# A change to a kernel

A Trainium2 kernel in raw Bass for eight cores. Each change is traced through the code before it is run; then its result is given, and at the end why.

## The inputs

From the reference program:

~~~python
D_MODEL = 1024
BATCH = 8
SEQ = 2048
DEPTH = 1
HEAD_DIM = 64
DIL_CONFIGS = ((128, 1), (512, 4), (2048, 16))
DIL_HEADS = 8
DIL_WIDTH = DIL_HEADS * HEAD_DIM
DIL_BLOCK = 64
NA_HEADS = 8
NA_WIDTH = NA_HEADS * HEAD_DIM
NA_ROWS_MAX = 8
NA_COLS = 16
GRID_W = 64
MEM_LEN = 256
MEM_HEADS = 4
MEM_HEAD_DIM = 128
MEM_WIDTH = MEM_HEADS * MEM_HEAD_DIM
ROPE_THETA = 500000.0
ROPE_DIM = HEAD_DIM // 4
N_BRANCH = 3
BRANCH_WIDTH = 512
EPS = 1e-6
NEG = -1e30
kernel_name = 'hybrid_dilated_neighbourhood_memory_block'
def setup_inputs(seed: int = 0) -> dict:
    key = jax.random.key(seed)
    ks = jax.random.split(key, 14)
    f32 = jnp.float32
    n_in = int(sum(_in_sizes()))
    def nrm(k, shape, scale):
        return jax.random.normal(k, shape, f32) * scale
    return {
        'x': nrm(ks[0], (BATCH, SEQ, D_MODEL), 1.0),
        'mem': nrm(ks[1], (BATCH, MEM_LEN, D_MODEL), 1.0),
        'pre_norm': 1.0 + nrm(ks[2], (DEPTH, D_MODEL), 0.05),
        'w_in': nrm(ks[3], (DEPTH, D_MODEL, n_in), D_MODEL ** -0.5),
        'merge_bias': nrm(ks[4], (DEPTH, N_BRANCH, D_MODEL), 0.1),
        'na_rpb': nrm(ks[5], (DEPTH, NA_HEADS, 2 * NA_ROWS_MAX - 1, 2 * NA_COLS - 1), 0.1),
        'mem_norm': 1.0 + nrm(ks[6], (DEPTH, D_MODEL), 0.05),
        'w_mem_kv': nrm(ks[7], (DEPTH, D_MODEL, 2 * MEM_WIDTH), D_MODEL ** -0.5),
        'w_branch_a': nrm(ks[8], (DEPTH, BRANCH_WIDTH, D_MODEL), BRANCH_WIDTH ** -0.5),
        'w_branch_b': nrm(ks[9], (DEPTH, BRANCH_WIDTH, D_MODEL), BRANCH_WIDTH ** -0.5),
        'w_branch_c': nrm(ks[10], (DEPTH, BRANCH_WIDTH, D_MODEL), BRANCH_WIDTH ** -0.5),
        'w_out': nrm(ks[11], (DEPTH, D_MODEL, D_MODEL), D_MODEL ** -0.5),
        'post_norm': 1.0 + nrm(ks[12], (DEPTH, D_MODEL), 0.05),
    }
~~~

## The kernel

This version passes the check below. Parts that the changes do not touch are left out, as marked.

~~~python
import numpy as np
import ml_dtypes
import concourse.bass as bass
import concourse.mybir as mybir
from concourse.bass_utils import run_bass_kernel_spmd
F32 = mybir.dt.float32
BF16 = mybir.dt.bfloat16
AF = mybir.ActivationFunctionType
ALU = mybir.AluOpType
S = 2048
D = 1024
NIN = 11264
DILS = (1, 4, 16)
OFF_B = 4608
# ... lines 15 to 22 left out
NW = 8
NX = 8
NXO = 6
# ... lines 26 to 31 stand in the diff
DENSE = (4, 5, 6, 7)
MPAIR = ((4, 5), (6, 7), (2, 3), (0, 1))
# ... lines 34 to 61 left out
def band_steps(g):
    dil = DILS[g]
    L = S // dil
    nb = L // 128
# ... lines 66 to 75 left out
    for r in range(dil):
        for j0 in range(0, nb, 2):
            st = []
            for j in (j0, j0 + 1):
# ... lines 80 to 82 left out
                q0 = r * L + lo
# ... lines 84 to 91 left out
class Once:
# ... lines 93 to 95 left out
    def wait_ge(self, sem, value):
        if value > self.passed.get(id(sem), 0):
            self.engine.wait_ge(sem, value)
            self.passed[id(sem)] = value
class Plan:
    def __init__(self):
        self.jobs = []
# ... lines 103 to 109 stand in the diff
        self.idx = {}
        self.issued = 0
        self.free = list(range(NW))
        self.freed = {s: ("dg", 0) for s in range(NW)}
        self.uses = {s: 0 for s in range(NW)}
# ... lines 115 to 121 stand in the diff
        self.qk_ready = {}
        self.qk_free = {}
        self.nd_free = (0, 0)
    def count(self, what, by=1):
        self.n[what] = self.n.get(what, 0) + by
        return self.n[what]
    def now(self, what):
        return self.n.get(what, 0)
    def add(self, kind, **at):
        at["kind"] = kind
        self.jobs.append(at)
        return at
    def turn(self, what, n):
        v = self.ring.get(what, 0)
        self.ring[what] = v + 1
        return v % n
    def later(self, slots, f):
        self.waiting.append([slots, f])
# ... lines 140 to 144 left out
    def bank(self, hold=False):
        while True:
            b = DENSE[self.bank_ring % len(DENSE)]
            self.bank_ring += 1
            if b not in self.held:
                break
        if hold:
            self.held.add(b)
        return b
    def allow(self, limit, after=None):
        self.limit = limit
        self.issue(after)
    def issue(self, after=None):
# ... lines 158 to 164 left out
    def weights(self, name):
        j = self.idx[name]
        assert j < self.issued, (name, j, self.issued)
        return dict(spec=j, slot=self.slot[j], loaded=self.loaded[j])
# ... lines 169 to 173 left out
def build():
    nc = bass.Bass("TRN2", target_bir_lowering=False)
    def din(name, shape, dt=F32):
        return nc.dram_tensor(name, list(shape), dt, kind="ExternalInput").ap()
# ... lines 178 to 184 left out
    g_mem = din("g_mem", [128, D])
# ... lines 186 to 194 left out
    def sb(name, shape, dt):
        return nc.sbuf_tensor(name, list(shape), dt).__enter__()
# ... lines 197 to 206 left out
    twos = sb("twos", [128, 128], BF16)
# ... lines 208 to 212 left out
    pt = sb("pt", [128, NPB, 1024], BF16)
    ps = [pt[:, i, :].rearrange("p (h x) -> p h x", h=2) for i in range(NPB)]
    maskA = sb("maskA", [128, 2, 512], BF16)
# ... lines 216 to 251 stand in the diff
    sqd = [at(32768 + 2048 * i, 2048, BF16) for i in range(2)]
    stat2 = stat[:, :, :].rearrange("p a b -> p (a b)")
    def sem(name):
        return nc.semaphore(name).__enter__()
    c_sem = {k: sem("d_" + k) for k in ("ident", "mb", "gpre", "rope0", "rope1", "gmem", "mask", "gpost")}
    s_set = sem("consts_set")
    s_x = [sem("x_loaded%d" % i) for i in range(NX)]
    s_w = [sem("w_loaded%d" % i) for i in range(NW)]
# ... lines 260 to 266 stand in the diff
        "x_squared", "x_root", "x_rstd", "x_normed", "x_transposed", "hT_by_act", "hT_by_dve"))
    S_ = {k: sem(k) for k in ("dg", "aev", "dev", "pa", "sc", "exp", "mask", "pv", "ae", "de", "arec", "frec", "rm",
                              "rot", "eb", "mg", "mb", "sig", "tt", "uu", "y")}
    s_dg, s_aev, s_dev, s_pa = S_["dg"], S_["aev"], S_["dev"], S_["pa"]
    s_sc, s_exp, s_mask, s_pv = S_["sc"], S_["exp"], S_["mask"], S_["pv"]
    s_ae, s_de, s_arec, s_frec, s_rm, s_rot, s_eb = (S_[k] for k in ("ae", "de", "arec", "frec", "rm", "rot", "eb"))
    s_mg, s_mb, s_sig, s_tt, s_uu, s_y = (S_[k] for k in ("mg", "mb", "sig", "tt", "uu", "y"))
    s_o, s_ss, s_ors, s_ord, s_on, s_fin = (sem(k) for k in (
        "o_done", "o_squared", "o_root", "o_rstd", "o_scaled", "o_final"))
    s_fx = [sem("fx_loaded%d" % i) for i in range(NXO)]
    s_out = [sem("out_stored%d" % i) for i in range(NON)]
    P = Plan()
    def spec(name, ap, nch):
        P.idx[name] = len(P.specs)
        P.specs.append((ap, nch))
    def spec_in(name, c0):
        spec(name, w_in[:, c0:c0 + 256], 8)
    for hf in range(2):
# ... lines 285 to 292 stand in the diff
    spec_in("B0k", OFF_B + 512)
    spec("KM1", w_mem[:, 256:512], 8)
# ... lines 295 to 305 left out
    for nh in range(2):
# ... lines 307 to 311 left out
    for nh in range(2):
        for i in range(2):
            spec("WO%d%d" % (nh, i), w_out[512 * i:512 * i + 512, 512 * nh:512 * nh + 512], 4)
# ... lines 315 to 328 stand in the diff
            if u == 0:
                st["j"] = group_start("v", wname, True, slot=slot, kp=kp, tok=[])
            j = st["j"]
# ... lines 332 to 341 left out
    def v_halves(pi, kp):
        hf, g = pi // 3, AORD[pi // 3][pi % 3]
        dil = DILS[g]
        nbt = S // dil // 128
        st = {}
# ... lines 347 to 353 left out
    def v_group(pi, kp):
        l = v_halves(pi, kp)
        return lambda: (l[0](), l[1]())
    def vB_group(hf, kp):
        st = {}
        l = [v_half("B%dv" % hf, hf, kp, u, (128 * (2 * kp + u), 1), (0, 16), kp == 7, st) for u in range(2)]
        return lambda: (l[0](), l[1]())
    def qk_group(w, which, tb):
        if w < 12:
            hf, g, jj = subs[w]
            wname, dil = "A%d%d%s" % (hf, g, "qk"[which]), DILS[g]
# ... lines 365 to 371 stand in the diff
            P.add("ev", j=j)
            if jj == 1 and tb == 3:
                P.release(wname)
        return f
    rot_of = [None, None]
# ... lines 377 to 385 stand in the diff
        return r
    def rope_chain(w, which, d1=2, d2=3):
# ... lines 388 to 394 left out
    def qk_groups(w, which):
        l = [qk_group(w, which, tb) for tb in range(4)]
        if w < 12:
            l[3] = both(l[3], rope_chain(w, which))
        return l
    def km_chunk(hp):
        def f():
            j = group_start("km", "KM%d" % hp, hp=hp)
            P.add("mm", j=j, u=0, tiles=None)
            group_done(j, aev=True)
            P.n["km%d" % hp] = j["aev"]
            P.n["mem_dg"] = j["dg"]
            P.add("ev", j=j)
            P.release("KM%d" % hp)
        return f
    def vm_chunk(mt):
        def f():
            j = group_start("vm", "VM0", mt=mt, w2=P.weights("VM1"))
            P.add("mm", j=j, u=0, tiles=None)
            group_done(j, aev=True)
            P.n["vm"] = j["aev"]
            P.n["mem_dg"] = j["dg"]
            P.add("ev", j=j)
            if mt == 1:
                P.release("VM0")
                P.release("VM1")
        return f
    def gate_chunk(kind, jp, tb):
        wname = "G%s%d" % (kind, jp // 2)
        def f():
# ... lines 425 to 431 stand in the diff
                j["pa"] = P.n["z_pa%d" % tb] = P.count("pa")
                j["za"] = P.now("za%d" % jp)
                P.gt_free[j["i"]] = (j["dev"], j["pa"])
# ... lines 435 to 443 left out
    def cq_chunk(h, tb):
        wname = "CQ%d" % (h // 2)
# ... lines 446 to 462 left out
    def bias_piece(pair, n):
        k = P.count("eb")
        P.add("bias", pair=pair, w0=NP * (n // 2), w1=(NP, NE)[n // 2], h=n % 2, i=(k - 1) % 2, use=(k + 1) // 2,
              mask=P.now("mask_of%d" % (pair - 2)))
        bias_load()
    def a_final(hf, jj):
# ... lines 469 to 471 left out
        P.later(1, lambda: P.add("arec", j=r))
        def prods():
# ... lines 474 to 481 stand in the diff
            pend_pv.pop(0)()
    def step(**a_):
        j = dict(n=P.count("sc"), ip=P.turn("p", NPB), **a_)
        j["pfree"] = P.p_free[j["ip"]]
        return j
    def att_items(w):
        hf, g, jj = subs[w]
# ... lines 489 to 491 left out
        dil = DILS[g]
        steps, blocks, mi = band_steps(g)
        segs_of = {}
        for si, st in enumerate(steps):
# ... lines 496 to 499 left out
        for bi, lst in segs_of.items():
            for (si, ti) in lst:
                tgt = si
                if bi > 0 and si == max(v_[0] for v_ in segs_of[bi - 1]) and dil == 1:
                    tgt = si + 1
                pv_steps[tgt].append((bi, si, ti))
# ... lines 506 to 514 stand in the diff
                j["mask"] = P.count("mask")
                P.add("mask", j=j)
            return mask
# ... lines 518 to 551 left out
    def run_window(w, dense):
        s_part, pv_part, nslots, n_pv = att_items(w)
        done = 0
        for n in range(nslots):
            drain_pv(1)
            mask = s_part(n)
# ... lines 558 to 570 left out
    vh = [v_halves(0, kp) for kp in range(8)]
    late = []
    def evict_later(f):
        def g():
            n = len(P.jobs)
            f()
# ... lines 577 to 630 stand in the diff
            for n in range(4):
                dense.insert(2 * n + 6, lambda n=n: bias_piece(0, n))
        run_window(w, dense)
# ... lines 634 to 649 stand in the diff
        def prod():
# ... lines 651 to 659 stand in the diff
        items = []
# ... lines 661 to 668 stand in the diff
                    P.add("maskB", j=j)
                def pv():
                    n = P.count("pv")
                    tiles = {t // 2 for (t, _, _, _, _) in st}
                    P.add("pvB", j=j, si=si, last=si == len(steps) - 1, hf=hf, jj=jj, nd=P.nd_free, pv=n,
                          need_v=max(P.v_ready[hf, t] for t in tiles))
# ... lines 675 to 680 left out
    def c_item(h, tb):
        def item():
            i = (4 * h + tb) % 4
            j = step(h=h, i=i, need=max(qc_ready[i], P.now("km%d" % (h // 2))))
            qc_free[i] = j["n"]
# ... lines 686 to 709 stand in the diff
            for n, item in enumerate(items):
                drain_pv(1)
                mask, pv = item()
# ... lines 713 to 716 left out
                goal = (n + 1) * len(dense) // len(items)
                while done < goal:
# ... lines 719 to 725 stand in the diff
                n = 0
                for b in range(3):
                    n = P.count("mg")
# ... lines 729 to 742 stand in the diff
                        P.release("WB%d" % b, "mb")
                    P.tick()
                P.add("msum", nch=4 * nh + nc4, tb=tb, n=n // 3)
    for k in ("pv", "pa", "ae", "de"):
        end[k] = P.now(k)
    wo = [[P.weights("WO%d%d" % (nh, i)) for i in range(2)] for nh in range(2)]
    def tensor_program(nc_):
        pe = Once(nc_.tensor)
        e = nc_.tensor
        def weights(w):
# ... lines 753 to 758 stand in the diff
                pe.wait_ge(s_htd, (t0 + n) // 2)
        for a in P.jobs:
            kind = a["kind"]
            if kind == "xtrans":
                tt = a["tt"]
                pe.wait_ge(c_sem["ident"], 16)
# ... lines 765 to 771 left out
                m.then_inc(s_tr, 1)
# ... lines 773 to 780 stand in the diff
                    tokens_ready(*a["tiles"])
# ... lines 782 to 798 left out
                elif g == "vm":
                    mt = j["mt"]
# ... lines 801 to 812 left out
            elif kind == "score":
                j = a["j"]
                pe.wait_ge(s_hta, 9)
# ... lines 816 to 827 stand in the diff
                pe.wait_ge(s_mask, a["need_m"])
                pe.wait_ge(s_ae, a["nd"][0])
                pe.wait_ge(s_de, a["nd"][1])
                pe.wait_ge(s_set, 2)
                vA, jj = vAs[a["vslot"]], a["jj"]
# ... lines 833 to 838 left out
                m.then_inc(s_pv, 1)
            elif kind == "scoreB":
# ... lines 841 to 853 stand in the diff
                pe.wait_ge(s_aev, a["need_v"])
                pe.wait_ge(s_mask, j["mask"])
                pe.wait_ge(s_ae, a["nd"][0])
                pe.wait_ge(s_de, a["nd"][1])
                st = j["st"]
# ... lines 859 to 865 left out
                m.then_inc(s_pv, 1)
            elif kind == "scoreC":
                j = a["j"]
                pe.wait_ge(s_exp, j["n"] - 1)
                pe.wait_ge(s_aev, j["need"])
                for mt in range(2):
                    m = e.matmul(bank(SB + mt), lhsT=kmT[:, j["h"], mt * 128:(mt + 1) * 128], rhs=qcs[j["i"]],
                                 start=True, stop=True)
# ... lines 874 to 896 stand in the diff
                    pe.wait_ge(s_ae, end["ae"])
                    pe.wait_ge(s_de, end["de"])
# ... lines 899 to 908 left out
                if a["wb"]:
                    wb = weights(a["wb"])
                else:
                    pe.wait_ge(s_wb, 48)
                    wb = wbs[b]
# ... lines 914 to 917 left out
        for tt in range(16):
# ... lines 919 to 932 left out
        b0 = MPAIR[tt % 4][0]
        return psall[:, b0 * 512:(b0 + 2) * 512]
    def scalar_program(nc_):
# ... lines 936 to 939 left out
        for a in P.jobs:
# ... lines 941 to 952 left out
            elif kind == "xtrans" and a["tt"] % 2 == 0:
                tt = a["tt"]
                dst = hT[:, :, tt * 128:(tt + 1) * 128] if tt < 16 else memT[:, :, (tt - 16) * 128:(tt - 15) * 128]
                act.wait_ge(s_tr, tt + 1)
                e.activation(out=dst, in_=bank(SB).bitcast(BF16).rearrange("p (c t) -> p c t", c=8),
                             func=AF.Copy).then_inc(s_hta, 1)
            elif kind == "ev":
# ... lines 960 to 962 left out
                if g == "v":
                    act.wait_ge(s_pv, j["vfree"])
                    e.activation(out=vAs[j["slot"]][:, 2 * j["kp"]:2 * j["kp"] + 2, :],
# ... lines 966 to 974 stand in the diff
                        nm = 512 // dil
                        dst = dst.rearrange("p (r m) -> p r m", r=dil)[:, :, tb * nm:(tb + 1) * nm]
                        o = o.rearrange("p (m r) -> p r m", r=dil)
                    e.activation(out=dst, in_=o, func=AF.Copy).then_inc(s_aev, 1)
                elif g == "km":
                    e.activation(out=kmT[:, 2 * j["hp"]:2 * j["hp"] + 2, :], in_=o.rearrange("p (u n) -> p u n", u=2),
                                 func=AF.Copy).then_inc(s_aev, 1)
                elif g == "vm":
                    e.activation(out=vm[:, j["mt"], :], in_=o, func=AF.Copy).then_inc(s_aev, 1)
                elif g in ("gateA", "gateB", "gateC"):
                    act.wait_ge(s_dev, j["free"][0])
                    act.wait_ge(s_pa, j["free"][1])
                    act.wait_ge(s_rot, 24)
                    e.activation(out=gts[j["i"]], in_=o, func=AF.Tanh, scale=0.5).then_inc(s_aev, 1)
# ... lines 989 to 1001 left out
            elif kind == "acc" and a["j"]["first"]:
                r = a["j"]
                act.wait_ge(s_norm, 18)
                act.wait_ge(s_pv, r["pv"])
                act.wait_ge(s_pa, r["acc_pa"])
                for acc, bk in ((accn, NB), (accd, DB)):
                    av, bv = block_views(acc, bk, r)
                    e.activation(out=av, in_=bv, func=AF.Copy).then_inc(s_ae, 1)
            elif kind == "bias":
                act.wait_ge(s_rp[a["i"]], 16 * a["use"])
                act.wait_ge(s_rot, 24)
                act.wait_ge(s_mask, a["mask"])
# ... lines 1014 to 1016 left out
            elif kind == "fin":
                r = a["j"]
# ... lines 1019 to 1025 stand in the diff
                act.wait_ge(s_mg, n)
                if n > 4:
# ... lines 1028 to 1031 left out
        for tt in range(16):
# ... lines 1033 to 1044 left out
        bi, b0, bw, dil, jj = r["bi"], r["b0"], r["bw"], r["dil"], r["jj"]
# ... lines 1046 to 1051 left out
    def vector_program(nc_):
# ... lines 1053 to 1056 left out
        for a in P.jobs:
# ... lines 1058 to 1101 left out
                dve.wait_ge(c_sem["mask"], 16)
# ... lines 1103 to 1118 left out
            elif kind == "maskB":
                j = a["j"]
                pair = j["pair"]
                dve.wait_ge(s_exp, j["n"])
                dve.wait_ge(s_eb, 4 * pair + 4)
# ... lines 1124 to 1126 left out
                m.then_inc(s_mask, 1)
            elif kind == "fin":
                r = a["j"]
                dve.wait_ge(s_pv, r["pv"])
# ... lines 1131 to 1137 stand in the diff
                dve.wait_ge(s_fden[r["i"]], r["den_n"])
                e.reciprocal(out=c, in_=c).then_inc(s_frec, 1)
            elif kind == "merge":
# ... lines 1141 to 1143 left out
                if n > 4:
                    m_, b_ = (n - 5) // 3, (n - 5) % 3
                    dve.wait_ge(s_uu if b_ < 2 else s_y, m_ + 1)
                e.tensor_tensor(out=tts[(n - 1) % 4], in0=bank(MPAIR[(n - 1) % 4][1]), in1=sgs[(n - 1) % 4],
                                op=ALU.mult).then_inc(s_tt, 1)
        dve.wait_ge(s_mg, 96)
        dve.wait_ge(c_sem["gpost"], 16)
# ... lines 1151 to 1165 left out
        for tt in range(16):
            scale_and_add(tt)
    def pool_program(nc_):
        pool = Once(nc_.gpsimd)
        e = nc_.gpsimd
        for a in P.jobs:
# ... lines 1172 to 1195 left out
            elif kind == "fprod":
                r = a["j"]
                pool.wait_ge(s_fback[r["i"]], r["back_n"])
                pool.wait_ge(s_de, r["de"])
                z = (zb if r["zkind"] == "B" else zc)[:, r["zj"], r["tb"] * 512:(r["tb"] + 1) * 512]
                e.tensor_tensor(out=z, in0=tN[r["i"]], in1=dS[r["i"]], op=ALU.mult).then_inc(s_pa, 1)
            elif kind == "wbload":
                pool.wait_ge(s_mask, end["mask"])
                pool.wait_ge(s_pa, end["pa"])
                pool.wait_ge(s_dev, end["dev"])
# ... lines 1206 to 1208 left out
            elif kind == "msum":
                n, sl = a["n"], slice(a["tb"] * 512, (a["tb"] + 1) * 512)
                pool.wait_ge(s_tt, 3 * n - 1)
# ... lines 1212 to 1222 stand in the diff
        e = nc_.sync
        for a in P.jobs:
            kind = a["kind"]
            if kind == "xload":
                tt, i = a["tt"], a["tt"] % NX
                if tt >= NX:
                    sp.wait_ge(s_norm, tt - NX + 1)
                src = x[tt * 128:(tt + 1) * 128, :] if tt < 16 else mem[(tt - 16) * 128:(tt - 15) * 128, :]
                e.dma_start(out=xss[i], in_=src).then_inc(s_x[i], 16)
# ... lines 1232 to 1254 stand in the diff
                    e.dma_start(out=Rs[o:o + 32, :], in_=src[o + 8:o + 16, :]).then_inc(s_gat[i], 16)
# ... lines 1256 to 1269 stand in the diff
                r = a["j"]
                sp.wait_ge(s_de, r["de"])
# ... lines 1272 to 1282 stand in the diff
                                ).then_inc(s_aback, 16)
            elif kind == "biasload":
                i = a["i"]
                sp.wait_ge(s_rot, 24)
                if a["k"] > 2:
                    sp.wait_ge(s_eb, a["k"] - 2)
                e.dma_start(out=rps[i][:, 0:64 * (a["w1"] - a["w0"])],
                            in_=rpbg[:, a["h"], 64 * a["w0"]:64 * a["w1"]]).then_inc(s_rp[i], 16)
            elif kind == "fden":
                r = a["j"]
                i = r["i"]
                sp.wait_ge(s_ae, r["ae"])
# ... lines 1295 to 1321 left out
                e.dma_start(out=gpost, in_=g_post[:, :]).then_inc(c_sem["gpost"], 16)
# ... lines 1323 to 1325 left out
        for tt in range(3, NXO):
            xo_load(sp, e, tt)
        for tt in range(16):
# ... lines 1329 to 1351 left out
    for g, dil in enumerate(DILS):
# ... lines 1353 to 1362 left out
    mask = np.stack([np.concatenate([band, band], axis=1), np.tile(band[:, 64:192], (1, 4))], axis=1)
# ... lines 1364 to 1411 left out
~~~

## The check

Each version is built for the chip and then run in the instruction-level simulator with its race detector on. The run must end, and the outputs must be finite and agree with the reference within bounds. A version can fail by a data race, a semaphore race, a deadlock, NaN or inf, wrong values, a read of memory that it has not written, or a refusal by the build. The simulator fills memory that was never written with NaN and refuses most reads of bytes that still belong to an earlier tile.

## Change 1, to the kernel above

~~~diff
--- before.py
+++ after.py
@@ -26,6 +26,7 @@
 NON = 3
 NPB = 4
 NFIN = 3
+NGT = 3
 NE = 23
 NP = 12
 SB, NB, DB = 2, 0, 1
@@ -103,7 +104,7 @@
         self.n = {}
         self.bank_ring = 0
         self.held = set()
-        self.emptied = {b: (0, 0) for b in DENSE}
+        self.emptied = {b: (0, 0, 0, 0) for b in DENSE}
         self.ring = {}
         self.waiting = []
         self.specs = []
@@ -115,7 +116,7 @@
         self.slot = {}
         self.loaded = {}
         self.limit = 0
-        self.gt_free = [(0, 0), (0, 0)]
+        self.gt_free = [(0, 0)] * NGT
         self.p_free = [0] * NPB
         self.v_ready = {}
         self.v_free = {}
@@ -216,36 +217,37 @@
     kmT = sb("kmT", [128, 4, 256], BF16)
     vm = sb("vm", [128, 2, 512], BF16)
     psall = nc.psum_tensor("psall", [128, 8 * 512], F32).__enter__()
-    arena = sb("arena", [128, 75264 // 2], BF16)
+    arena = sb("arena", [128, 73216 // 2], BF16)
     def at(off, size, dt):
         v = arena[:, off // 2:(off + size) // 2]
         return v if dt is BF16 else v.bitcast(dt)
     def bank(i):
         return psall[:, i * 512:(i + 1) * 512]
-    QK0 = (16384, 0, 8192)
-    qk = [[at(QK0[i] + 4096 * which, 4096, BF16) for which in range(2)] for i in range(3)]
-    vAs = [at(o, 8192, BF16).rearrange("p (t n) -> p t n", t=16) for o in (32768, 24576)]
-    ropeT = [[at(40960 + 2048 * (2 * g + k), 2048, F32) for k in range(2)] for g in range(3)]
-    rots = [[at(53248 + 1024 * (2 * i + k), 1024, BF16) for k in range(2)] for i in range(2)]
-    rt = [at(57344 + 2048 * k, 2048, F32) for k in range(2)]
-    ebr = [at(o, 5888, BF16).rearrange("p (h w q) -> p h w q", h=2, w=NE) for o in (40960, 52992)]
-    rps = [at(o, 3072, F32) for o in (46848, 49920)]
-    dS = [at(58880 + 4096 * i, 2048, F32) for i in range(NFIN)]
-    tN = [at(60928 + 4096 * i, 2048, F32) for i in range(NFIN)]
-    gts = [at(71168 + 2048 * i, 2048, F32) for i in range(2)]
+    qT = [at(4096 * i, 4096, BF16) for i in range(3)]
+    kT = [at(12288 + 4096 * i, 4096, BF16) for i in range(2)]
+    qk = (qT, kT)
+    vAs = [at(o, 8192, BF16).rearrange("p (t n) -> p t n", t=16) for o in (28672, 20480)]
+    ropeT = [[at(36864 + 2048 * (2 * g + k), 2048, F32) for k in range(2)] for g in range(3)]
+    rots = [[at(49152 + 1024 * (2 * i + k), 1024, BF16) for k in range(2)] for i in range(2)]
+    rt = [at(53248 + 2048 * k, 2048, F32) for k in range(2)]
+    ebr = [at(o, 5888, BF16).rearrange("p (h w q) -> p h w q", h=2, w=NE) for o in (36864, 48896)]
+    rps = [at(o, 3072, F32) for o in (42752, 45824)]
+    dS = [at(54784 + 4096 * i, 2048, F32) for i in range(NFIN)]
+    tN = [at(56832 + 4096 * i, 2048, F32) for i in range(NFIN)]
+    gts = [at(67072 + 2048 * i, 2048, F32) for i in range(NGT)]
     qcs = [memT[:, 2 * i:2 * i + 2, :].rearrange("p c n -> p (c n)") for i in range(4)]
     xss = [a_[:, i // 2, 1024 * (i % 2):1024 * (i % 2) + 1024] for a_ in (accn, accd) for i in range(4)]
     sqs = [za[:, i, :].bitcast(F32) for i in range(4)]
     hbs = [pt[:, i, :] for i in range(4)]
-    gbc, gbm = qk[2][0].bitcast(F32), qk[2][1].bitcast(F32)
+    gbc, gbm = qT[2].bitcast(F32), kT[1].bitcast(F32)
     yT = at(0, 32768, BF16).rearrange("p (c s) -> p c s", c=8)
     sgs = [at(32768 + 2048 * i, 2048, F32) for i in range(4)]
     tts = [at(40960 + 2048 * i, 2048, F32) for i in range(4)]
     uu = at(49152, 2048, F32)
-    wbs = [at(52992 + 4096 * i, 4096, BF16).rearrange("p (c n) -> p c n", c=4) for i in range(3)]
-    gpost = at(65280, 4096, F32)
+    wbs = [at(51200 + 4096 * i, 4096, BF16).rearrange("p (c n) -> p c n", c=4) for i in range(3)]
+    gpost = at(63488, 4096, F32)
     hflat = hT[:, :, :].rearrange("p c s -> p (c s)")
-    xos = [at(69376, 4096, F32), pt[:, 0:2, :].rearrange("p a b -> p (a b)").bitcast(F32),
+    xos = [at(67584, 4096, F32), pt[:, 0:2, :].rearrange("p a b -> p (a b)").bitcast(F32),
            pt[:, 2:4, :].rearrange("p a b -> p (a b)").bitcast(F32)] + [
         hflat[:, 2048 * i:2048 * i + 2048].bitcast(F32) for i in range(3)]
     ons = [hflat[:, 2048 * i:2048 * i + 2048].bitcast(F32) for i in range(3, 6)]
@@ -260,7 +262,7 @@
     s_wb = sem("wb_loaded")
     s_rp = [sem("rp_loaded%d" % i) for i in range(2)]
     s_gat = [sem("rope_gathered%d" % i) for i in range(2)]
-    s_back = [[sem("rope_back%d%d" % (i, k)) for k in range(2)] for i in range(3)]
+    s_back = [[sem("rope_back_%s%d" % ("qk"[k], i)) for i in range(3 - k)] for k in range(2)]
     s_aden, s_ascr, s_aback = sem("a_den"), sem("a_scr"), sem("a_back")
     s_fden, s_fscr, s_fback = ([sem(k + str(i)) for i in range(NFIN)] for k in ("f_den", "f_scr", "f_back"))
     s_sq, s_rs, s_rstd, s_norm, s_tr, s_hta, s_htd = (sem(k) for k in (
@@ -285,8 +287,8 @@
         for g in AORD[hf]:
             for s, sn in ((2, "v"), (0, "q"), (1, "k")):
                 spec_in("A%d%d%s" % (hf, g, sn), 512 * (3 * g + s) + 256 * hf)
+    spec_in("B0v", OFF_B + 1024)
     spec_in("B0q", OFF_B)
-    spec_in("B0v", OFF_B + 1024)
     spec("KM0", w_mem[:, 0:256], 8)
     spec("VM0", w_mem[:, 512:768], 8)
     spec("VM1", w_mem[:, 768:1024], 8)
@@ -315,14 +317,13 @@
     P.allow(1)
     def group_start(kind, wname, hold=False, **a_):
         b = P.bank(hold)
-        fa, fd = P.emptied[b]
-        return dict(g=kind, w=P.weights(wname), bank=b, fa=fa, fd=fd, **a_)
+        return dict(g=kind, w=P.weights(wname), bank=b, emptied=P.emptied[b], **a_)
     def group_done(j, aev=False, dev=False):
         j["dg"] = P.count("dg")
         P.held.discard(j["bank"])
         j["aev"] = P.count("aev") if aev else 0
         j["dev"] = P.count("dev") if dev else 0
-        P.emptied[j["bank"]] = (j["aev"], j["dev"])
+        P.emptied[j["bank"]] = (j["aev"], j["dev"], 0, 0)
     subs = [(hf, g, jj) for hf in range(2) for g in AORD[hf] for jj in range(2)]
     def v_half(wname, slot, kp, u, tok, tiles, last, st):
         def f():
@@ -365,7 +366,8 @@
         else:
             wname, dil, jj = "B%d%s" % ((w - 12) // 2, "qk"[which]), 1, (w - 12) % 2
         def f():
-            j = group_start("qk", wname, jj=jj, which=which, tb=tb, slot=w % 3, dil=dil, free=P.qk_free.get(w % 3, 0))
+            slot = w % (3 - which)
+            j = group_start("qk", wname, jj=jj, which=which, tb=tb, slot=slot, dil=dil, free=P.qk_free.get((which, slot), 0))
             P.add("mm", j=j, u=0, tiles=(4 * tb, 4))
             group_done(j, aev=True)
             P.qk_ready[w, which, tb] = j["aev"]
@@ -377,9 +379,9 @@
     def rope_gather(w, which):
         i = P.turn("rot", 2)
         k = P.count("rot")
-        r = dict(w=w, which=which, slot=w % 3, i=i, k=k, use=(k + 1) // 2, aev=P.qk_ready[w, which, 3],
+        r = dict(w=w, which=which, slot=w % (3 - which), i=i, k=k, use=(k + 1) // 2, aev=P.qk_ready[w, which, 3],
                  g=subs[w][1], back=rot_of[i])
-        r["back_n"] = 32 * P.count("back%d%d" % (r["slot"], which))
+        r["back_n"] = 32 * P.count("back%d%d" % (which, r["slot"]))
         rot_of[i] = r
         P.qk_ready[w, which] = r
         P.add("gather", j=r)
@@ -425,7 +427,7 @@
             j = group_start("gate" + kind, wname, jp=jp, tb=tb)
             P.add("mm", j=j, u=0, tiles=(4 * tb, 4))
             group_done(j, aev=True, dev=True)
-            j["i"] = P.turn("gt", 2)
+            j["i"] = P.turn("gt", NGT)
             j["free"] = P.gt_free[j["i"]]
             P.n["z%s%d_%d" % (kind, jp, tb)] = j["dev"]
             if kind == "A":
@@ -474,8 +476,9 @@
             r["pa"] = P.count("pa", 4)
             P.n["za%d" % (2 * hf + jj)] = r["pa"]
             P.add("aprod", j=r)
-        P.later(2, lambda: P.add("aback", j=r))
-        P.later(4, prods)
+        P.later(2, lambda: P.add("ascr", j=r))
+        P.later(3, lambda: P.add("aback", j=r))
+        P.later(5, prods)
     pend_pv = []
     def drain_pv(keep):
         while len(pend_pv) > keep:
@@ -506,9 +509,9 @@
         ptile = {}
         def s_part(si):
             st = steps[si]
-            j = step(slot=w % 3, w=w, mms=[t[:4] for t in st], back=[P.qk_ready[w, which]["back_n"] for which in range(2)],
+            j = step(w=w, mms=[t[:4] for t in st], back=[P.qk_ready[w, which]["back_n"] for which in range(2)],
                      lo=st[0][3], hi=st[-1][3] + st[-1][2], mi=mi)
-            P.qk_free[w % 3] = j["n"]
+            P.qk_free[0, w % 3] = P.qk_free[1, w % 2] = j["n"]
             ptile[si] = j
             P.add("score", j=j)
             def mask():
@@ -577,54 +580,66 @@
             late.extend(a_ for a_ in P.jobs[n:] if a_["kind"] == "ev")
             P.jobs[n:] = [a_ for a_ in P.jobs[n:] if a_["kind"] != "ev"]
         return g
-    todo = [(t + 2, vh[t // 2][t % 2]) for t in range(16)]
-    todo += [(10 + 2 * tb, qk_group(0, 0, tb)) for tb in range(4)]
+    todo = [(t + 3, vh[t // 2][t % 2]) for t in range(16)]
+    todo += [(it, qk_group(0, 0, tb)) for tb, it in enumerate((10, 11, 14, 18))]
+    todo += [(it, qk_group(0, 1, tb)) for tb, it in enumerate((15, 16, 17, 19))]
     todo.sort(key=lambda e_: e_[0])
-    for tt in range(3):
+    GATE = {3: 0, 9: 1, 13: 2}
+    P.allow(2, after=5)
+    P.allow(3, after=10)
+    def x_load(tt):
+        if tt in GATE:
+            P.add("xgate", w=P.weights(("A00v", "A00q", "A00k")[GATE[tt]]))
         P.add("xload", tt=tt)
-    P.add("xgate", use=1)
-    for tt in range(3, NX):
-        P.add("xload", tt=tt)
+    for tt in range(NX):
+        x_load(tt)
     did = 0
-    AFTER = {6: 2, 11: 3, 14: 4}
     for it in range(20):
-        if it < 18:
+        if it < 16:
             P.add("xnorm", tt=it)
-            if it + NX < 18:
-                P.add("xload", tt=it + NX)
-        if it in AFTER:
-            P.allow(AFTER[it], after=it)
-        if it == 16:
-            P.allow(len(P.specs), after=15)
-        if 1 <= it <= 18:
-            P.add("xtrans", tt=it - 1)
+        if it == 15:
+            P.allow(5, after=15)
+        if it + NX < 18:
+            x_load(it + NX)
+        if 2 <= it < 18:
+            P.add("xtrans", tt=it - 2)
         P.jobs.extend(late)
         late.clear()
         while did < len(todo) and todo[did][0] <= it:
             evict_later(todo[did][1])()
             did += 1
-        if it >= 17:
-            for tb in ((0, 1), (2,), (3,))[it - 17]:
-                evict_later(qk_group(0, 1, tb))()
+            if did == len(todo) - 1:
+                P.jobs.extend(late)
+                late.clear()
+                chain_q = rope_gather(0, 0)
     P.jobs.extend(late)
-    chains = [rope_gather(0, which) for which in range(2)]
-    after = [("rot", 0), ("scatter", 0), ("rot", 1), None, ("scatter", 1)]
-    for n, f_ in enumerate(qk_groups(1, 0) + qk_groups(1, 1)):
+    chain_k = rope_gather(0, 1)
+    P.add("rot", j=chain_q)
+    P.add("scatter", j=chain_q)
+    fill = qk_groups(1, 0) + [v_group(1, kp) for kp in range(4)]
+    with_ = {0: [("xnorm", 16)], 1: [("xnorm", 17)], 2: [("xtrans", 16)], 3: [("xtrans", 17)]}
+    for n, f_ in enumerate(fill):
+        if n == 2:
+            P.add("rot", j=chain_k)
+            P.add("scatter", j=chain_k)
         f_()
-        if n < len(after) and after[n] is not None:
-            P.add(after[n][0], j=chains[after[n][1]])
-        if n >= 5:
+        for kind, tt in with_.get(n, ()):
+            P.add(kind, tt=tt)
+        if n == 4:
+            P.allow(len(P.specs), after=15)
+        if n > 4:
             P.tick()
     for w in range(12):
         vl = []
         if w < 2:
-            vl = [v_group(1, 4 * w + kp) for kp in range(4)]
+            vl = [v_group(1, 4 + kp) for kp in range(4)] if w == 0 else []
         elif w < 10:
             vl = [v_group(w // 2 + 1, 4 * (w % 2) + kp) for kp in range(4)]
         else:
             vl = [vB_group(0, 4 * (w % 2) + kp) for kp in range(4)]
-            vl += [km_chunk(0), vm_chunk(0), vm_chunk(1)] if w == 10 else [km_chunk(1)]
-        dense = qk_groups(w + 2, 0) + vl + qk_groups(w + 2, 1)
+        dense = qk_groups(w + 1, 1) + vl + qk_groups(w + 2, 0)
+        if w >= 10:
+            dense += [km_chunk(0), vm_chunk(0), vm_chunk(1)] if w == 10 else [km_chunk(1)]
         if w == 11:
             dense.insert(1, bias_load)
             dense.insert(2, bias_load)
@@ -634,16 +649,20 @@
     sc_c = float(128 ** -0.5)
     fin_free = [0] * NFIN
     fin_n = {}
-    def fin(zkind, zj, tb, pv):
+    def fin(zkind, zj, tb, pv, banks=(NB, DB)):
         i = P.turn("fin", NFIN)
-        r = dict(zkind=zkind, zj=zj, tb=tb, i=i, free=fin_free[i], pv=pv, ae=P.count("ae"), de=P.count("de"),
+        r = dict(zkind=zkind, zj=zj, tb=tb, banks=banks, i=i, free=fin_free[i], pv=pv, ae=P.count("ae"), de=P.count("de"),
                  z=P.n["z%s%d_%d" % (zkind, zj, tb)], frec=P.count("frec"))
         nd_ = 32 if zkind == "B" else 16
         r["back_before"] = fin_n.get(("back", i), 0)
         r["scr_n"] = fin_n[("scr", i)] = fin_n.get(("scr", i), 0) + 16
         for k in ("den", "back"):
             r[k + "_n"] = fin_n[(k, i)] = fin_n.get((k, i), 0) + nd_
-        P.nd_free = (r["ae"], r["de"])
+        if banks == (NB, DB):
+            P.nd_free = (r["ae"], r["de"])
+        else:
+            P.emptied[banks[0]] = (0, 0, 0, r["de"])
+            P.emptied[banks[1]] = (0, 0, r["ae"], 0)
         assert r["free"] is not None
         fin_free[i] = None
         P.add("fin", j=r)
@@ -651,9 +670,9 @@
             fin_free[i] = P.n["z_pa%d" % tb] = P.count("pa")
             P.add("fprod", j=r)
         P.later(1, lambda: P.add("fden", j=r))
-        P.later(2, lambda: (P.add("frec", j=r), P.add("fscr", j=r)))
-        P.later(3, lambda: P.add("fback", j=r))
-        P.later(4, prod)
+        P.later(3, lambda: (P.add("frec", j=r), P.add("fscr", j=r)))
+        P.later(4, lambda: P.add("fback", j=r))
+        P.later(6, prod)
     def b_items(pair, b):
         hf, jj, w = pair // 2, pair % 2, 12 + pair
         steps = nablocks[b]
@@ -661,8 +680,8 @@
         for si, st in enumerate(steps):
             def item(si=si, st=st):
                 need = max([P.qk_ready[w, 0, b]] + [P.qk_ready[w, 1, t // 4] for (t, _, _, _, _) in st])
-                j = step(slot=w % 3, st=st, b=b, pair=pair, need=need, ncol=st[-1][4] + 64 * st[-1][2])
-                P.qk_free[w % 3] = j["n"]
+                j = step(w=w, st=st, b=b, pair=pair, need=need, ncol=st[-1][4] + 64 * st[-1][2])
+                P.qk_free[0, w % 3] = P.qk_free[1, w % 2] = j["n"]
                 P.add("scoreB", j=j)
                 def mask():
                     j["mask"] = P.n["mask_of%d" % pair] = P.count("mask")
@@ -686,24 +705,29 @@
             P.add("scoreC", j=j)
             def pv():
                 n = P.count("pv")
-                P.add("pvC", j=j, h=h, nd=P.nd_free, pv=n, need_v=P.now("vm"))
+                last = (h, tb) == (3, 3)
+                banks = (NB, DB) if last else (P.bank(), P.bank())
+                emptied = [(0, 0) + P.nd_free] if last else [P.emptied[b] for b in banks]
+                P.add("pvC", j=j, h=h, banks=banks, emptied=emptied, pv=n, need_v=P.now("vm"))
                 P.p_free[j["ip"]] = n
-                fin("C", h, tb, n)
+                fin("C", h, tb, n, banks)
             return None, pv
         return item
     nablocks = na_blocks()
     for pair in range(4):
         w = 12 + pair
-        qkl, vl, gal = [], [], []
+        kl, ql, vl, gal = [], [], [], []
+        if pair < 3:
+            kl = qk_groups(w + 1, 1)
         if pair < 2:
-            qkl = qk_groups(w + 2, 0) + qk_groups(w + 2, 1)
+            ql = qk_groups(w + 2, 0)
             vl = [vB_group(1, 4 * pair + kp) for kp in range(4)]
         else:
             gal = [gate_chunk("A", 2 * (pair - 2) + n // 4, n % 4) for n in range(8)]
         for b in range(4):
             items = b_items(pair, b) + [c_item(pair, b)]
             dense = [cq_chunk(pair, b), gate_chunk("B", pair, b), gate_chunk("C", pair, b)]
-            dense += qkl[2 * b:2 * b + 2] + vl[b:b + 1] + gal[2 * b:2 * b + 2]
+            dense += kl[b:b + 1] + ql[b:b + 1] + vl[b:b + 1] + gal[2 * b:2 * b + 2]
             if pair < 3:
                 dense.insert(2, lambda: bias_piece(pair + 1, b))
             done = 0
@@ -719,7 +743,6 @@
                     dense[done]()
                     done += 1
     end = {k: P.now(k) for k in ("dg", "aev", "dev", "sc", "mask")}
-    emptied = dict(P.emptied)
     for nh in range(2):
         for nc4 in range(4):
             for tb in range(4):
@@ -729,14 +752,15 @@
                     P.count("mb")
                     if n in (2, 3):
                         drain_pv(3 - n)
-                    if n == 8:
+                    if n == 13:
                         P.add("wbload")
                     if n == 16:
                         P.add("oload")
                     if nh == 0 and nc4 == 0 and tb == 3 and b == 0:
                         assert not P.waiting
                     P.add("merge", nh=nh, nc4=nc4, tb=tb, b=b, n=n, ml=P.weights("ML%d%d%d" % (nh, b, nc4 // 2)),
-                          wb=P.weights("WB%d" % b) if nh == 0 else None, z=P.now("z_pa%d" % tb))
+                          wb=P.weights("WB%d" % b) if nh == 0 else None, z=P.now("z_pa%d" % tb),
+                          emptied=[P.emptied.get(b_, (0, 0, 0, 0)) for b_ in MPAIR[(n - 1) % 4]])
                     if nc4 % 2 == 1 and tb == 3:
                         P.release("ML%d%d%d" % (nh, b, nc4 // 2), "mg")
                     if nh == 0 and nc4 == 3 and tb == 3:
@@ -753,6 +777,9 @@
             pe.wait_ge(s_w[w["slot"]], w["loaded"])
             src, nch = P.specs[w["spec"]]
             return ring[w["slot"]][:, 0:nch * src.shape[1]].rearrange("p (c n) -> p c n", c=nch)
+        def bank_empty(counts):
+            for s_, n in zip((s_aev, s_dev, s_ae, s_de), counts):
+                pe.wait_ge(s_, n)
         def tokens_ready(t0, n):
             pe.wait_ge(s_hta, (t0 + n - 1) // 2 + 1)
             if t0 + n >= 2:
@@ -773,8 +800,7 @@
             elif kind == "mm":
                 j, g = a["j"], a["j"]["g"]
                 if a["u"] == 0:
-                    pe.wait_ge(s_aev, j["fa"])
-                    pe.wait_ge(s_dev, j["fd"])
+                    bank_empty(j["emptied"])
                 wv = weights(j["w"])
                 o = bank(j["bank"])
                 if a["tiles"] is not None:
@@ -816,12 +842,12 @@
                 pe.wait_ge(s_htd, 9)
                 pe.wait_ge(s_exp, j["n"] - 1)
                 for which in range(2):
-                    pe.wait_ge(s_back[j["slot"]][which], j["back"][which])
-                qT, kT = qk[j["slot"]]
+                    pe.wait_ge(s_back[which][j["w"] % (3 - which)], j["back"][which])
+                q_, k_ = qT[j["w"] % 3], kT[j["w"] % 2]
                 for (kt, q0, nq, scol) in j["mms"]:
                     for h in range(2):
-                        m = e.matmul(bank(SB + h)[:, scol:scol + nq], lhsT=kT[h * 64:(h + 1) * 64, kt * 128:kt * 128 + 128],
-                                     rhs=qT[h * 64:(h + 1) * 64, q0:q0 + nq], start=True, stop=True)
+                        m = e.matmul(bank(SB + h)[:, scol:scol + nq], lhsT=k_[h * 64:(h + 1) * 64, kt * 128:kt * 128 + 128],
+                                     rhs=q_[h * 64:(h + 1) * 64, q0:q0 + nq], start=True, stop=True)
                 m.then_inc(s_sc, 1)
             elif kind == "pv":
                 pe.wait_ge(s_aev, a["need_v"])
@@ -841,13 +867,13 @@
                 j = a["j"]
                 pe.wait_ge(s_exp, j["n"] - 1)
                 pe.wait_ge(s_aev, j["need"])
-                qT, kT = qk[j["slot"]]
+                q_, k_ = qT[j["w"] % 3], kT[j["w"] % 2]
                 for (t, u0, n, s0, off) in j["st"]:
                     q0 = 512 * j["b"] + 64 * u0
                     for h in range(2):
                         m = e.matmul(bank(SB + h)[:, off:off + 64 * n],
-                                     lhsT=kT[h * 64:(h + 1) * 64, 128 * t:128 * t + 128],
-                                     rhs=qT[h * 64:(h + 1) * 64, q0:q0 + 64 * n], start=True, stop=True)
+                                     lhsT=k_[h * 64:(h + 1) * 64, 128 * t:128 * t + 128],
+                                     rhs=q_[h * 64:(h + 1) * 64, q0:q0 + 64 * n], start=True, stop=True)
                 m.then_inc(s_sc, 1)
             elif kind == "pvB":
                 j, jj = a["j"], a["jj"]
@@ -874,23 +900,24 @@
                 m.then_inc(s_sc, 1)
             elif kind == "pvC":
                 j = a["j"]
+                nb, db = a["banks"]
                 pe.wait_ge(s_aev, a["need_v"])
                 pe.wait_ge(s_exp, j["n"])
-                pe.wait_ge(s_ae, a["nd"][0])
-                pe.wait_ge(s_de, a["nd"][1])
+                for counts in a["emptied"]:
+                    bank_empty(counts)
                 for mt in range(2):
-                    e.matmul(bank(NB), lhsT=vm[:, mt, a["h"] * 128:(a["h"] + 1) * 128], rhs=ps[j["ip"]][:, mt, :],
+                    e.matmul(bank(nb), lhsT=vm[:, mt, a["h"] * 128:(a["h"] + 1) * 128], rhs=ps[j["ip"]][:, mt, :],
                              start=(mt == 0), stop=(mt == 1))
                 for mt in range(2):
-                    m = e.matmul(bank(DB), lhsT=twos[:, :], rhs=ps[j["ip"]][:, mt, :], start=(mt == 0), stop=(mt == 1))
+                    m = e.matmul(bank(db), lhsT=twos[:, :], rhs=ps[j["ip"]][:, mt, :], start=(mt == 0), stop=(mt == 1))
                 m.then_inc(s_pv, 1)
             elif kind == "merge":
                 tb, b, n = a["tb"], a["b"], a["n"]
                 b0, b1 = MPAIR[(n - 1) % 4]
                 sl = slice(tb * 512, (tb + 1) * 512)
                 if n <= 2:
-                    pe.wait_ge(s_aev, max(emptied[b0][0], emptied[b1][0]))
-                    pe.wait_ge(s_dev, max(emptied[b0][1], emptied[b1][1]))
+                    for counts in a["emptied"]:
+                        bank_empty(counts)
                 elif n == 3:
                     pe.wait_ge(s_exp, end["sc"])
                 elif n == 4:
@@ -966,9 +993,9 @@
                                  in_=o.rearrange("p (u n) -> p u n", u=2), func=AF.Copy).then_inc(s_aev, 1)
                 elif g == "qk":
                     act.wait_ge(s_sc, j["free"])
-                    if j["slot"] == 2:
+                    if j["slot"] == 2 - j["which"]:
                         act.wait_ge(s_norm, 18)
-                    dst, dil, tb = qk[j["slot"]][j["which"]], j["dil"], j["tb"]
+                    dst, dil, tb = qk[j["which"]][j["slot"]], j["dil"], j["tb"]
                     if dil == 1:
                         dst = dst[:, tb * 512:(tb + 1) * 512]
                     else:
@@ -1019,7 +1046,7 @@
                 act.wait_ge(s_pv, r["pv"])
                 act.wait_ge(s_pa, r["free"])
                 act.wait_ge(s_rot, 24)
-                e.activation(out=dS[r["i"]], in_=bank(DB), func=AF.Copy).then_inc(s_ae, 1)
+                e.activation(out=dS[r["i"]], in_=bank(r["banks"][1]), func=AF.Copy).then_inc(s_ae, 1)
             elif kind == "merge":
                 b, n, nch = a["b"], a["n"], 4 * a["nh"] + a["nc4"]
                 act.wait_ge(c_sem["mb"], 16)
@@ -1131,7 +1158,7 @@
                 dve.wait_ge(s_pa, r["free"])
                 dve.wait_ge(s_dev, r["z"])
                 z = (zb if r["zkind"] == "B" else zc)[:, r["zj"], r["tb"] * 512:(r["tb"] + 1) * 512]
-                e.tensor_tensor(out=tN[r["i"]], in0=bank(NB), in1=z, op=ALU.mult).then_inc(s_de, 1)
+                e.tensor_tensor(out=tN[r["i"]], in0=bank(r["banks"][0]), in1=z, op=ALU.mult).then_inc(s_de, 1)
             elif kind == "frec":
                 r = a["j"]
                 c = cB[r["i"]][:, 0:8 if r["zkind"] == "B" else 4]
@@ -1212,11 +1239,12 @@
                 if n > 1:
                     pool.wait_ge(s_y, n - 1)
                 ta, tb_, tc = (tts[(3 * n - 3 + b) % 4] for b in range(3))
+                pool.wait_ge(s_sc, end["sc"])
+                pool.wait_ge(s_pv, end["pv"])
+                pool.wait_ge(s_mask, end["mask"])
                 e.tensor_tensor(out=uu, in0=ta, in1=tb_, op=ALU.add).then_inc(s_uu, 1)
                 pool.wait_ge(s_uu, n)
                 pool.wait_ge(s_tt, 3 * n)
-                pool.wait_ge(s_sc, end["sc"])
-                pool.wait_ge(s_pv, end["pv"])
                 e.tensor_tensor(out=yT[:, a["nch"], sl], in0=uu, in1=tc, op=ALU.add).then_inc(s_y, 1)
     def sync_program(nc_):
         sp = Once(nc_.sync)
@@ -1232,23 +1260,23 @@
                 if tt == 0:
                     e.dma_start(out=ident[:, :], in_=c_ident[:, :]).then_inc(c_sem["ident"], 16)
                     e.dma_start(out=gbc, in_=g_pre[:, :]).then_inc(c_sem["gpre"], 16)
+                if tt == 17:
+                    e.dma_start(out=gbm, in_=g_mem[:, :]).then_inc(c_sem["gmem"], 16)
                 if tt == 15:
-                    e.dma_start(out=gbm, in_=g_mem[:, :]).then_inc(c_sem["gmem"], 16)
-                if tt == 17:
-                    e.dma_start(out=at(40960, 4096, F32).rearrange("p (k n) -> p k n", k=2),
+                    e.dma_start(out=at(36864, 4096, F32).rearrange("p (k n) -> p k n", k=2),
                                 in_=c_rope[:, 0:2, :]).then_inc(c_sem["rope0"], 16)
                     e.dma_start(out=maskA[:, :, :], in_=c_mask[:, :, :]).then_inc(c_sem["mask"], 16)
             elif kind == "xgate":
-                sp.wait_ge(s_w[0], 16 * a["use"])
+                sp.wait_ge(s_w[a["w"]["slot"]], a["w"]["loaded"])
             elif kind == "gather":
                 r = a["j"]
-                src, i = qk[r["slot"]][r["which"]], r["i"]
+                src, i = qk[r["which"]][r["slot"]], r["i"]
                 R, Rs = rots[i]
                 sp.wait_ge(s_aev, r["aev"])
                 if r["back"] is not None:
                     p_ = r["back"]
                     sp.wait_ge(s_rot, p_["k"])
-                    sp.wait_ge(s_back[p_["slot"]][p_["which"]], p_["back_n"])
+                    sp.wait_ge(s_back[p_["which"]][p_["slot"]], p_["back_n"])
                 for h in range(2):
                     o = 64 * h
                     e.dma_start(out=R[o:o + 64, :], in_=src[o:o + 16, :]).then_inc(s_gat[i], 16)
@@ -1256,14 +1284,14 @@
                     e.dma_start(out=Rs[o + 32:o + 64, :], in_=src[o:o + 8, :]).then_inc(s_gat[i], 16)
             elif kind == "scatter":
                 r = a["j"]
-                dst = qk[r["slot"]][r["which"]]
+                dst = qk[r["which"]][r["slot"]]
                 sp.wait_ge(s_rot, r["k"])
                 for h in range(2):
                     o = 64 * h
                     e.dma_start(out=dst[o:o + 16, :], in_=rots[r["i"]][0][o:o + 64, :]).then_inc(
-                        s_back[r["slot"]][r["which"]], 16)
+                        s_back[r["which"]][r["slot"]], 16)
                 if r["k"] == 4:
-                    e.dma_start(out=at(45056, 8192, F32).rearrange("p (k n) -> p k n", k=4),
+                    e.dma_start(out=at(40960, 8192, F32).rearrange("p (k n) -> p k n", k=4),
                                 in_=c_rope[:, 2:6, :]).then_inc(c_sem["rope1"], 16)
                     e.dma_start(out=mb_sb[:, :], in_=mbias[:, :]).then_inc(c_sem["mb"], 16)
             elif kind == "aden":
@@ -1272,11 +1300,13 @@
                 sp.wait_ge(s_ascr, 16 * (r["k"] - 1))
                 for h in range(2):
                     e.dma_start(out=cA[64 * h:64 * h + 64, :], in_=accd[64 * h:64 * h + 1, r["jj"], :]).then_inc(s_aden, 16)
-            elif kind == "aback":
+            elif kind == "ascr":
                 r = a["j"]
                 sp.wait_ge(s_arec, r["k"])
                 sp.wait_ge(s_aback, 32 * (r["k"] - 1))
                 e.dma_start(out=scr_a[:, :].rearrange("h (p c) -> (h p) c", p=64), in_=cA[:, :]).then_inc(s_ascr, 16)
+            elif kind == "aback":
+                r = a["j"]
                 sp.wait_ge(s_ascr, 16 * r["k"])
                 for h in range(2):
                     e.dma_start(out=accd[64 * h:64 * h + 64, r["jj"], :], in_=scr_a[h:h + 1, :].broadcast_to((64, S))
~~~

### Trace

1. The hunks, in order.
- `NGT = 3`; `emptied` becomes four counts (aev, dev, ae, de); `gt_free` gets three entries.
- Arena 75264 to 73216 bytes. Three q slots and two k slots replace three q/k pairs. `vAs` to `gts` move down 4096; `wbs`, `gpost`, `xos[0]` move down 1792; `yT`, `sgs`, `tts`, `uu` stay.
- `s_back` is indexed [which][slot]. Spec `B0v` precedes `B0q`.
- `group_start`/`group_done`, `qk_group`, `rope_gather` and `qk_free` follow the new keys.
- `a_final` splits off `ascr`; `fin` gets `banks` and longer delays.
- The prologue is rescheduled. k of w+1 and q of w+2 are computed in window w.
- `pvC` takes dense banks 4 to 7 except for (3,3). Merges carry `emptied`. `wbload` moves from n=8 to n=13. The `msum` waits come earlier.
- Engine programs follow the renames; the `gmem` and `rope0` loads swap tiles.

2. Arena in bytes. qT occupies 0..12288, kT 12288..20480, vAs[1] 20480..28672, vAs[0] 28672..36864, ropeT 36864..49152, rots to 53248, rt to 57344. ebr[0] is 36864..42752, rps 42752..48896, ebr[1] 48896..54784. dS/tN are 54784..67072, and gts 67072 + 3·2048 = 73216, exactly the end. Everything from vAs to gts moves by the same 4096, so overlaps inside that group are as before. The new relations are with the late buffers.

3. Late buffers.
- `yT` 0..32768 now covers qT, kT, vAs[1] and half of vAs[0]. Its Pool writer waits `s_sc` and `s_pv` at their ends.
- sgs[0] and sgs[1] lie on vAs[0]. `vB_group` passes `hf` as slot, so pairs 2 and 3 read vAs[1]; vAs[0] is last read in pair 1. The ACT write follows `s_mg`, a later PE matmul; matmuls complete in order by the Trainium skill's TensorE page.
- sgs[2], sgs[3] lie on ebr[0], if pair parity picks ebr. PE waited `s_mask` for pair 2's pvB before `mg` 3, so ACT inherits that order.
- tts[3] is 47104..49152 and cuts 256 bytes into ebr[1]. Writer and `maskB` reader are both DVE; PE waited `s_mask` for pair 3's pvB before `mb` 4, and the writer waits `s_mb` at 4. The ebr writer is ACT, and `maskB` waited `s_eb` at `4 * pair + 4` = 16.
- `uu` 49152..51200 is now wholly inside ebr[1]. Could Pool write it while DVE still masks pair 3? The added `pool.wait_ge(s_mask, end["mask"])` precedes the first add.
- wbs 51200..63488 meets ebr[1] and dS/tN; `wbload` waits mask, pa and dev ends. gpost meets dS[2], tN[2], gts[0]; xos[0] meets gts. The `oload` waits are largely left out; the old places needed the same kinds of wait.

4. Slots of q and k. Window w scores read qT[w%3], kT[w%2]. It writes kT[(w+1)%2], last read in window w-1, and qT[(w+2)%3], also of w-1. Both keys are set by `P.qk_free[0, w % 3] = P.qk_free[1, w % 2] = j["n"]`, and ACT waits `s_sc` to that. At w=0 k slot 1 and q slot 2 hold gbm and gbc: `j["slot"] == 2 - j["which"]` picks exactly these and waits `s_norm` 18. Earlier groups use q slots 0, 1 and k slot 0 only.

5. Rotary chains. Order is q0, k0, q1, k1, q2, ... with `rots` alternating. q0's gather fires at it=18, when only k tb 3 (it=19) remains, after `late` has put q's evictions in the job list. k0 gathers after the loop; then rot and scatter follow. q1's gather is at fill n=3; the ticks at n=5,6,7 give rot and scatter. k1 is k=4, whose scatter issues `rope1` before q2 (k=5) is rotated. In window 1 (8 chunks) k2 is gathered with the fourth chunk, and a delay of three puts its scatter by the seventh, before window 2's scores. q may spill over a window; it has one to spare. All 24 rotations are added in window 10, before `bias_load` in window 11. The back counts use the same which/slot key everywhere.

6. Prologue tiles. v of tile t runs at t+3 with xtrans t+1 already listed. q runs at 10, 11, 14, 18: tb 2 needs tile 11, transposed at it 13; tb 3 needs 15, at it 17. k at 15, 16, 17, 19 is later still. hbs has four slots and the transpose lag is two, so reuse at tile it-4 is already transposed. xnorm 16 and 17 run in the fill; `gmem` is issued before xload 17, itself listed at it=9 and waiting `s_norm` 10. No cycle there.

7. Does the early `P.allow(2, after=5)` stall a queue? The xgates at tiles 9 and 13 need weights gated by tiles 5 and 10, which load earlier, so that side is acyclic. If the loading queue also performed xnorm, it would block ahead of its own work. The wload and xnorm handlers are left out; the presence of an explicit `after` fits a wait on another engine's counter. This stays open as a risk.

8. Weights. w=1's q uses A00q, and v_group(1) uses spec 3, allowed by `P.allow(5, after=15)`. From window 10 the last Ak, B0v, B0q, KM0, VM0, VM1, B0k, KM1 make eight, equal to NW. Use order matches the new spec order.

9. `pvC` banks. Two `P.bank()` calls return distinct unheld banks. PE waits all four counts of each. `fin` then records de for the numerator bank (read by DVE) and ae for the denominator bank (read by ACT), matching `zip(counts, (s_aev, s_dev, s_ae, s_de))` in content. The next dense group waits those. `nd_free` is left alone for these, so pvB still tracks banks 0 and 1. (3,3) returns to 0/1 with `nd_free` taken after pvB's fin.

10. Merges. At most two pvs are pending: pvB last goes out at n=2, pvC(3,3) at n=3. Banks 4..7 at n=1, 2 use current `emptied`; banks 0, 1 at n=4 wait end ae/de. No dense bank is taken after merge 1. The last fprod, delayed six from n=3, lands about n=8, before the `not P.waiting` assertion at n=10 and `wbload` at 13.

11. Could Pool's earlier waits in msum 1 deadlock? `s_pv` end needs pvC(3,3), which precedes merge 3 on PE. That needs fin B's ae/de, whose slot is freed by an fprod already listed before it (`assert r["free"] is not None`), hence ahead of msum 1 on Pool. No cycle. The same assertion with six ticks is met if a block and an item span six ticks; the tick lines are left out.

12. `a_final`: ascr waits arec and the former aback; aback waits ascr of its own k. Finals are a window apart, so ascr k+1 never queues before aback k. gts gets a third slot with its own `gt_free`.

13. No fault is established. The riskiest new access is `uu` over ebr[1], closed by `pool.wait_ge(s_mask, end["mask"])`. Remaining doubt sits in the early weight allowance (a hang) and the `fin_free` assertion (a build refusal), both resting on unseen lines. The forecast is a pass.

Verdict before the run: it passes the check (chance of passing: 75 in 100).

### Result

The version passed the check. It also gave the right result on a Trainium2 chip.

## Why change 1 passed

A near version deadlocked:

~~~text
DeadlockException: Deadlock detected!
simulate(): machine quiescent with 5 timeline(s) still parked — deadlock:
  Core 0: PL waits for an instruction of its own.
  Core 0: PL is stuck at I-10757 (EventSemaphore, just before kernel.py:1234): pa (Sem157) is 63 and must be >= 64. PL I-10763 (TensorTensor, kernel.py:1228) would add 1, but comes 6 instructions after this wait, on the same engine.
  Core 0: SP is stuck at I-11584 (EventSemaphore, just before kernel.py:1352): pa (Sem157) is 63 and must be >= 64. PL I-10763 (TensorTensor, kernel.py:1228) would add 1, but comes 6 instructions after I-10757, where PL is stuck.
[cut]
~~~

From that version to this one:

~~~diff
--- before.py
+++ after.py
@@ -753,5 +753,5 @@
                     if n in (2, 3):
                         drain_pv(3 - n)
-                    if n == 8:
+                    if n == 13:
                         P.add("wbload")
                     if n == 16:
~~~

The easy place to break is the job order on Pool. `wbload` waits `pool.wait_ge(s_pa, end["pa"])`, the final count of `pa`, to which every `fprod` job adds one, and Pool itself runs those jobs. So every `fprod` must be listed before `wbload`. Change 1 lengthens the chain of `fin`: the product moves from `P.later(4, prod)` to `P.later(6, prod)`. The last `fin` comes from `drain_pv(3 - n)` at n=3, and `P.tick()` runs once per merge. If that merge's tick counts first (the tick body is left out), four ticks end at n=6, ahead of the old `if n == 8:`, while six end at n=8, after the `wbload` listed at the top of that trip. `if n == 13:` keeps it right, and `assert not P.waiting` at n=10 guarantees that the last product is listed by then.

The near version differs only in `n == 8`. Its message fits: "pa (Sem157) is 63 and must be >= 64", with the missing increment from PL I-10763, six instructions after PL's own wait I-10757. SP, stuck on the same count, follows from that. The rule, from code and message: an engine cannot wait for an increment that its own stream issues later.

The trace in hindsight. The forecast was right. Step 10 decided it: the last product "lands about n=8", before the assertion at n=10 and `wbload` at 13. It did not add that n=8 itself would be too early, and step 13 ranked `uu` first instead.

Step 6 is false in "`gmem` is issued before xload 17": the `if tt == 17:` block follows `e.dma_start(out=xss[i], in_=src)`, so `gmem` is issued after that tile's load. Its "with xtrans t+1 already listed" also fails for t=15: that tile's v runs at it=18, where `if 2 <= it < 18:` lists no transpose, and tile 16 follows only in the fill. This does no harm, since that group needs only tile 15, listed at it=17.

The pass settles the doubts in step 7 (the early allowance) and in steps 11 and 13 (the `fin_free` assertion held, and no queue stalled). Steps 3 (`oload` waits, ebr parity), 7 (weight loads) and 11 (ticks per block) rested on left-out lines.

To carry over. When a change lengthens the delay of deferred jobs that raise a counter, recount the trip at which the last one is listed, and check that every same-engine wait for the counter's final total comes later in that engine's stream.
